# A change to a kernel

A Trainium2 kernel in Tile. Each change is traced through the code before it is run; then its result is given, and at the end why.

## The inputs

From the reference program:

~~~python
D_MODEL = 1024
BATCH = 1
SEQ = 512
DEPTH = 1
GRID_W = 64
D_MIX = 256
N_BRANCH = 4
EPS = 1e-6
HY_ORDER = 2
HY_SHORT = 3
HY_BANDS = 16
HY_EMB = 2 * HY_BANDS + 1
HY_FFN = 64
HY_TARGET = 1e-2
HY_FAST_DECAY = 0.3
HY_SLOW_DECAY = 1.5
FN_GROUPS = 4
MLA_HEADS = 4
MLA_NOPE = 64
MLA_ROPE = 32
MLA_V = 64
MLA_Q_RANK = 256
MLA_KV_RANK = 128
ROPE_THETA = 10000.0
Q_BLOCK = 128
NA_HEADS = 4
NA_HEAD_DIM = D_MIX // NA_HEADS
NA_WIN_R = 8
NA_WIN_C = 16
N_EXPERTS = 16
EC_CAPACITY_FACTOR = 2
D_FF_EXPERT = 1024
PLE_DIM = 256
HY_COLS = 3 * D_MIX
FN_COLS = D_MIX
NA_COLS = 3 * D_MIX
GATE_COLS = N_BRANCH * D_MODEL
IN_SIZES = (HY_COLS, FN_COLS, MLA_Q_RANK, MLA_KV_RANK, MLA_ROPE, NA_COLS, GATE_COLS)
IN_COLS = sum(IN_SIZES)
kernel_name = "hybrid_hyena_fnet_mla_natten_ec_moe_encoder"
~~~

The reference program's inputs, by name, type and shape:

~~~text
x: float32 [1, 512, 1024]
p: float32 [1, 1, 512, 256]
norm1_g: float32 [1, 1024]
w_in: float32 [1, 1024, 6304]
b_gate: float32 [1, 4096]
hy_conv_w: float32 [1, 3, 768]
hy_conv_b: float32 [1, 768]
hf_w1: float32 [1, 33, 64]
hf_b1: float32 [1, 64]
hf_freq: float32 [1, 2, 64]
hf_w2: float32 [1, 64, 64]
hf_b2: float32 [1, 64]
hf_w3: float32 [1, 64, 1024]
hy_skip: float32 [1, 2, 256]
q_norm_g: float32 [1, 256]
w_uq: float32 [1, 256, 384]
kv_norm_g: float32 [1, 128]
w_ukv: float32 [1, 128, 512]
rpb: float32 [1, 4, 15, 31]
w_br: float32 [1, 4, 256, 1024]
w_out: float32 [1, 1024, 1024]
norm2_g: float32 [1, 1024]
w_router: float32 [1, 1024, 16]
w_e_gate: float32 [1, 16, 1024, 1024]
w_e_up: float32 [1, 16, 1024, 1024]
w_e_down: float32 [1, 16, 1024, 1024]
norm3_g: float32 [1, 1024]
w_ple_gate: float32 [1, 1024, 1024]
w_ple_proj: float32 [1, 256, 1024]
final_g: float32 [1024]
~~~

## The kernel

This version passes the check below. Parts that the changes do not touch are left out, as marked.

~~~python
import math
from contextlib import ExitStack, contextmanager
import numpy as np
import concourse.bass as bass
from concourse import mybir
F32 = mybir.dt.float32
F32R = mybir.dt.float32r
I32 = mybir.dt.int32
U32 = mybir.dt.uint32
AF = mybir.ActivationFunctionType
ALU = mybir.AluOpType
AX = mybir.AxisListType
PSUM = bass.MemoryType.PSUM
DRAM = bass.MemoryType.DRAM
D = 1024
T = 512
R, C = 8, 64
NE, CAP = 16, 64
EPS = 1e-6
NEG = -1.0e30
TWO_PI_1 = 6.28125
TWO_PI_2 = float(np.float32(2 * math.pi - 6.28125))
TWO_PI_3 = float(np.float32(2 * math.pi - 6.28125 - float(np.float32(2 * math.pi - 6.28125))))
MAGIC = 12582912.0
PI_CLAMP = 3.1415925
TP = np.arange(T)
NAT = (TP % R) * C + TP // R
PAR = np.array([r * C + 2 * c2 + par for par in range(2) for c2 in range(32) for r in range(8)])
NW = 18
BIG = 10
HEAP = 26
MB = 11
EP = 9
NP = 14
LP = 100
FN = (2, 4)
XW = (0, 3)
SQP = (0, 2)
LB, LS, LC = 100, 0, 100
JOBS = {0: [("b", LB, 1), ("b", LB, 2)], 1: [("s", LS, 0), ("b", LB, 3)], 2: [("c", LC, 0)], 3: [("s", LS, 1)], 4: [("c", LC, 1)], 5: [("s", LS, 2)], 6: [("c", LC, 2)], 7: [("s", LS, 3)], 8: [("c", LC, 3)], 9: [("s", LS, 4)], 10: [("c", LC, 4)], 11: [("s", LS, 5)], 12: [("c", LC, 5)], 13: [("s", LS, 6)], }
KS = 4
SOLO = (14, 15)
TPOOL = 1
NB0 = 1
SM = {}
def _smalls_layout():
    off = 0
    for name, n in (("g1", 8), ("bg", 32), ("cw0", 6), ("cw1", 6), ("cw2", 6), ("cb", 6), ("sk", 4), ("qg", 2),
                    ("kg", 1), ("g3", 8), ("g2", 8), ("fr0", 1), ("fr1", 1), ("fb1", 1), ("fb2", 1)):
        SM[name] = (off, n)
        off += n
    return off
NSM = _smalls_layout()
def shape_constants():
# ... lines 55 to 78 left out
    c["c_rope"] = np.stack([np.tile(co, (4, 1)), np.tile(si, (4, 1))], axis=1)
# ... lines 80 to 87 left out
    wb = win.copy()
    wb[0] = 0.0
# ... lines 90 to 98 left out
        masks.append(np.repeat(np.where(ok, 0.0, NEG), 8, axis=1))
# ... lines 100 to 102 left out
    c["c_nat"] = np.tile(NAT[None, :], (128, 1))
    return {k: np.ascontiguousarray(v, dtype=np.float32) for k, v in c.items()}
def layouts(inp):
# ... lines 106 to 136 left out
    def put(name, v):
        off, n = SM[name]
        v = np.asarray(v).reshape(n, -1).T
        sm[:v.shape[0], off:off + n] = v
# ... lines 141 to 150 left out
    put("fr0", a["hf_freq"][0, 0])
    put("fr1", a["hf_freq"][0, 1])
    put("fb1", a["hf_b1"][0])
    put("fb2", a["hf_b2"][0])
    o["sm"] = sm
    o["hf_w1"] = a["hf_w1"][0]
# ... lines 157 to 171 left out
def body(tc, nc, A, out, dbg=None, stop=None):
    with ExitStack() as ctx:
        _body(ctx, tc, nc, A, out, dbg or {}, stop)
def _body(ctx, tc, nc, A, out, dbg, stop):
    act, dve, pool, pe, sp = nc.scalar, nc.vector, nc.gpsimd, nc.tensor, nc.sync
    def tap(name, ap, idx=None):
        if name in dbg:
            sp.dma_start(dbg[name] if idx is None else dbg[name][idx], ap)
    p0 = ctx.enter_context(tc.tile_pool(name="p0", bufs=1))
    dram = ctx.enter_context(tc.tile_pool(name="dram", bufs=1, space=DRAM))
    psum = ctx.enter_context(tc.tile_pool(name="psum", bufs=1, space=PSUM))
    NBANK = {"mm": 2, "pj": 1, "y": 1, "b": 2, "t": 2}
    def ps(tag):
        return psum.tile([128, 512], F32, name=f"ps_{tag}", tag=tag, bufs=NBANK[tag])
    sm = p0.tile([128, NSM], F32, name="sm")
    act.dma_start(sm, A["sm"])
    ident = p0.tile([128, 128], F32, name="ident")
    ones = p0.tile([128, 1], F32, name="ones")
    dve.memset(ones, 1.0)
    rfil = p0.tile([128, 4], F32, name="rfil")
    tiny = ctx.enter_context(tc.tile_pool(name="tiny", bufs=1))
    rbs = p0.tile([128, 512], F32, name="rbs")
    def S(name, i=0):
        o, n = SM[name]
        return sm[:, o + i:o + i + 1]
    hbg = p0.tile([128, 32], F32, name="hbg")
    dve.tensor_scalar(hbg, sm[:, SM["bg"][0]:SM["bg"][0] + 32], 0.5, None, op0=ALU.mult)
    def small(n, tag, dt=F32, bufs=8):
        return tiny.tile([128, 16], dt, name=tag, tag=tag, bufs=bufs)[:, :n]
    def rows(ap, b):
        return bass.AP(tensor=ap.tensor, offset=ap.offset + b * 16 * D, ap=[[D, 16], [C * D, 8], [1, D]])
    def rstd(v, scale, out=None, tag="r"):
        n = v.shape[1]
        ve = small(n, tag + "v", bufs=2)
        dve.tensor_scalar(ve, v, scale, EPS, op0=ALU.mult, op1=ALU.add)
        i = small(n, tag + "i", I32, bufs=2)
        dve.tensor_scalar(i, ve.bitcast(I32), 1, None, op0=ALU.arith_shift_right)
        dve.tensor_scalar(i, i, -1.0, 1597463007.0, op0=ALU.mult, op1=ALU.add)
        y = i.bitcast(F32)
        t = small(n, tag + "t", bufs=2)
        for it in range(3):
            dve.tensor_mul(t, y, y)
            dve.scalar_tensor_tensor(t, t, -0.5, ve, op0=ALU.mult, op1=ALU.mult)
            if it == 2:
                y2 = out if out is not None else small(n, tag + "o", bufs=2)
            else:
                y2 = y
            dve.scalar_tensor_tensor(y2, t, 1.5, y, op0=ALU.add, op1=ALU.mult)
            y = y2
        return y
    def row_bcast(r, tag="b"):
        p = ps(tag)
        for b in range(4):
            pe.matmul(p[:, b * 128:(b + 1) * 128], r[:, b:b + 1].to_broadcast([128, 128]), ident,
                      start=True, stop=True)
        return p
    ring = ctx.enter_context(tc.tile_pool(name="ring", bufs=6))
    mpool = ctx.enter_context(tc.tile_pool(name="mp", bufs=1))
    def MT(name, dt=F32):
        return mpool.tile([128, 512], dt, name=name, tag="m", bufs=MB)
    def YT(name, dt=F32R):
        return mpool.tile([128, 512], dt, name=name, tag="y", bufs=8)
    ctxL = ctx.enter_context(ExitStack())
    ctxR = ctx.enter_context(ExitStack())
    hpool = ctxL.enter_context(tc.tile_pool(name="hT", bufs=1))
    wsp = ctxL.enter_context(tc.tile_pool(name="wsplit", bufs=2))
    gp = ctxL.enter_context(tc.tile_pool(name="gp", bufs=1))
    rb = ctxL.enter_context(tc.tile_pool(name="rb", bufs=4))
    ctxB = ctxR.enter_context(ExitStack())
    pin = ctxB.enter_context(tc.tile_pool(name="pin", bufs=8, side="right"))
    heap = ctxB.enter_context(tc.tile_pool(name="heap", bufs=HEAP, side="right"))
    def H(name, dt=F32):
        return heap.tile([128, 512], dt, name=name, tag="h")
    def PIN(name):
        return pin.tile([128, 512], F32, name=name, tag="p")
    def U_():
        return gp.tile([128, 528], F32, name="U", tag="U", bufs=2)
    wq = {}
    def wload(key, src):
        t = ring.tile([128, 1024], F32, name="w", tag="w")
        sp.dma_start(t, src)
        wq[key] = t
    def wsplit(key):
        raw = wq.pop(key)
        hi = wsp.tile([128, 1024], F32R, name="whi", tag="whi")
        act.copy(hi, raw)
        lo = wsp.tile([128, 1024], F32R, name="wlo", tag="wlo")
        dve.tensor_sub(lo, raw, hi.bitcast(F32))
        return hi, lo
    def split(name, v, alloc=H, eng=dve):
        n, w = v.shape
        hi = (YT if name == "ht" else alloc)(name + "h", F32R)[0:n, 0:w]
        lo = (YT if name == "P" else MT if name == "M" else alloc)(name + "l", F32R)[0:n, 0:w]
        act.copy(hi, v)
        eng.tensor_sub(lo, v, hi.bitcast(F32))
        return hi, lo
    def mms(p, w, ws, m, ms, start, stop):
        mm3(p, w[0][:, ws], w[1][:, ws], m[0][:, ms], m[1][:, ms], start, stop)
    act.dma_start(ident, A["c_id"])
    zt = H("zt")
    act.dma_start(zt[0:33], A["c_z"])
    w1 = H("w1")
    act.dma_start(w1[0:33, 0:64], A["hf_w1"])
    act.dma_start(w1[0:64, 64:128], A["hf_w2"])
    hhi = [hpool.tile([128, 512], F32R, name=f"hhi{k}") for k in range(8)]
    hlo = [hpool.tile([128, 512], F32R, name=f"hlo{k}") for k in range(8)]
    xt_ = []
    for i in range(4):
        t = ring.tile([128, 1024], F32, name="w", tag="w")
        sp.dma_start(t.rearrange("p (k t) -> p k t", k=2), A["xT"][:, 2 * i:2 * i + 2])
        if i in XW:
            wload(XW.index(i), A["w_in"][XW.index(i)])
        xt_.append(t)
    w01 = []
    for k in range(8):
        x = xt_[k // 2][:, (k % 2) * 512:(k % 2 + 1) * 512]
        act.activation(hhi[k], x, AF.Copy, scale=S("g1", k))
        dve.scalar_tensor_tensor(hlo[k], x, S("g1", k), hhi[k].bitcast(F32), op0=ALU.mult, op1=ALU.subtract)
        if k == 1:
            w01.append(wsplit(0))
    w01.append(wsplit(1))
    sq = None
    for k in range(8):
        x = xt_[k // 2][:, (k % 2) * 512:(k % 2 + 1) * 512]
        s2 = H("sq")
        if k in SQP:
            pool.tensor_mul(s2, x, x)
        else:
            act.activation(s2, x, AF.Square)
        if sq is None:
            sq = s2
        else:
            dve.tensor_add(sq, sq, s2)
    w3 = [H("w3a"), H("w3b")]
    for o in range(2):
        sp.dma_start(w3[o][0:64], A["hf_w3"][:, o * 512:(o + 1) * 512])
    win = []
    for i in range(4):
        t = YT("win", F32)
        sp.dma_start(t, A["c_win"][:, i])
        win.append(t)
    wload(2, A["w_in"][2])
    ht = []
    for i in range(4):
        t = H("ht")
        sp.dma_start(t, A["c_ht"][i])
        ht.append(t)
    for m in range(3, 6):
        wload(m, A["w_in"][m])
    p = ps("t")
    for b in range(4):
        pe.matmul(p[:, b:b + 1], sq[:, b * 128:(b + 1) * 128], ones, start=True, stop=True)
    act.copy(rbs, row_bcast(rstd(p[:, 0:4], 1.0 / D)))
    def sin_layer(p, fr, fb):
        a = H("sa")[0:64]
        dve.tensor_scalar(a, p, S(fb)[0:64], S(fr)[0:64], op0=ALU.add, op1=ALU.mult)
        k = H("sk")[0:64]
        dve.tensor_scalar(k, a, 1.0 / (2 * math.pi), MAGIC, op0=ALU.mult, op1=ALU.add)
        dve.tensor_scalar(k, k, MAGIC, None, op0=ALU.subtract)
        for c in (TWO_PI_1, TWO_PI_2, TWO_PI_3):
            dve.scalar_tensor_tensor(a, k, -c, a, op0=ALU.mult, op1=ALU.add)
        dve.tensor_scalar(a, a, PI_CLAMP, -PI_CLAMP, op0=ALU.min, op1=ALU.max)
        act.activation(a, a, AF.Sin)
        return a
    def mm3(p, whi, wlo, mhi, mlo, start, stop):
        pe.matmul(p, whi, mhi, start=start, stop=False)
        pe.matmul(p, whi, mlo, start=False, stop=False)
        pe.matmul(p, wlo, mhi, start=False, stop=stop)
    def proj(whi, wlo):
        p = ps("mm")
        for k in range(8):
            s = slice(k * 128, (k + 1) * 128)
            mm3(p, whi[:, s], wlo[:, s], hhi[k], hlo[k], k == 0, k == 7)
        return p
    def proj_in(m, dst, view=None):
        p = proj(*(w01[m] if m < 2 else wsplit(m)))
        if view is None:
            dve.tensor_mul(dst, p, rbs)
        else:
            dve.tensor_mul(view(dst), p.rearrange("p (c a r) -> p a c r", a=2, r=8),
                           rbs.rearrange("p (c a r) -> p a c r", a=2, r=8))
    UC = []
    for m in range(6):
        U = U_()
        dve.memset(U[:, 0:1], 0.0)
        dve.memset(U[:, 527:528], 0.0)
        proj_in(m, U[:, 8:520])
        dve.tensor_copy(U[:, 1:8], U[:, 512:519])
        dve.tensor_copy(U[:, 520:527], U[:, 9:16])
        t1 = H("c1")
        act.activation(t1, U[:, 8:520], AF.Identity, bias=S("cb", m), scale=S("cw1", m))
        dve.scalar_tensor_tensor(t1, U[:, 0:512], S("cw0", m), t1, op0=ALU.mult, op1=ALU.add)
        uc = H("uc")
        ov = uc.rearrange("p (a c r) -> p a c r", a=2, r=8)
        u2 = U[:, 16:528].rearrange("p (c a r) -> p a c r", a=2, r=8)
        t2 = t1.rearrange("p (c a r) -> p a c r", a=2, r=8)
        for par in range(2):
            dve.scalar_tensor_tensor(ov[:, par], u2[:, par], S("cw2", m), t2[:, par], op0=ALU.mult, op1=ALU.add)
        tap("uc", uc, m)
        UC.append(uc)
        if m == FN[0]:
            p = ps("b")
            pe.matmul(p[0:64], w1[0:33, 0:64], zt[0:33], start=True, stop=True)
            h1 = sin_layer(p[0:64], "fr0", "fb1")
        if m == FN[1]:
            p = ps("b")
            pe.matmul(p[0:64], w1[0:64, 64:128], h1, start=True, stop=True)
            h2 = sin_layer(p[0:64], "fr1", "fb2")
    ht = [split("ht", t) for t in ht]
    Pt, Mt = [], []
    prs = ps("t")
    for i in range(4):
        fb = []
        for o in range(2):
            p = ps("b")
            pe.matmul(p, h2[:, i * 128:(i + 1) * 128], w3[o][0:64], start=True, stop=True)
            f = H("fb")
            dve.tensor_mul(f, p, win[i])
            fb.append(f)
        P_, M_, Q_ = H("P"), H("M"), H("Q")
        for o in range(2):
            s = slice(o * 256, (o + 1) * 256)
            dve.tensor_add(P_[:, s], fb[o][:, 0:256], fb[o][:, 256:512])
            dve.tensor_sub(M_[:, s], fb[o][:, 0:256], fb[o][:, 256:512])
            act.activation(fb[o], fb[o], AF.Square)
            pool.tensor_add(Q_[:, s], fb[o][:, 0:256], fb[o][:, 256:512])
        Pt.append(split("P", P_, eng=dve))
        Mt.append(split("M", M_, eng=dve))
        for j in range(4):
            pe.matmul(prs[:, i * 4 + j:i * 4 + j + 1], Q_[:, j * 128:(j + 1) * 128], ones, start=True, stop=True)
    q4 = small(16, "q4", bufs=1)
    act.copy(q4, prs[:, 0:16])
    rq = small(4, "rq", bufs=1)
    dve.tensor_reduce(rq, q4.rearrange("p (i j) -> p j i", i=4), axis=AX.X, op=ALU.add)
    rstd(rq, 1.0, out=rfil)
    tap("rfil", rfil)
    KR, KI = [], []
    for fc in range(2):
        fs = slice(fc * 128, (fc + 1) * 128)
        fi = slice(256 + fc * 128, 256 + (fc + 1) * 128)
        for src, sl, dst in ((Pt, fs, KR), (Mt, fi, KI)):
            pr = []
            for par in (1, 0):
                p = ps("b")
                for j in range(2):
                    mms(p, ht[par * 2 + j], sl, src[par * 2 + j], slice(0, 512), j == 0, j == 1)
                if par:
                    od = H("od")
                    act.copy(od, p)
            kk = [MT("K0"), MT("K1")]
            dve.tensor_add(kk[0], p, od)
            dve.tensor_sub(kk[1], p, od)
            dst.append(kk)
    if stop == "filter":
        return
    hi_t = []
    for fc in range(2):
        r = []
        for tab in range(2):
            t = H("hi")
            sp.dma_start(t, A["c_hi"][fc, :, tab])
            r.append(t)
        hi_t.append(r)
    def long_conv(z, o):
        zt = []
        for par in range(2):
            p = ps("t")
            for j in range(2):
                for c in range(2):
                    pe.transpose(p[:, j * 256 + c * 128:j * 256 + (c + 1) * 128],
                                 z[c][:, par * 256 + j * 128:par * 256 + (j + 1) * 128], ident)
            zt.append(split("zt", p))
        Aq, Wq = [], []
        for fc in range(2):
            zz = []
            for tab in range(2):
                sl = slice(tab * 256 + fc * 128, tab * 256 + (fc + 1) * 128)
                p = ps("b")
                for par in range(2):
                    for j in range(2):
                        mms(p[:, par * 256:(par + 1) * 256], ht[par * 2 + j], sl, zt[par],
                            slice(j * 256, (j + 1) * 256), j == 0, j == 1)
                od = H("od")
                act.copy(od[:, 0:256], p[:, 256:512])
                q = H("ZZ")
                dve.tensor_add(q[:, 0:256], p[:, 0:256], od[:, 0:256])
                dve.tensor_sub(q[:, 256:512], p[:, 0:256], od[:, 0:256])
                zz.append(q)
            zr, zi = zz
            s = slice(o * 256, (o + 1) * 256)
            y, m1 = H("yy"), H("m1")
            for h in range(2):
                hs = slice(h * 256, (h + 1) * 256)
                kr, ki = KR[fc][h][:, s], KI[fc][h][:, s]
                dve.tensor_mul(y[:, hs], zr[:, hs], kr)
                dve.tensor_mul(m1[:, hs], zi[:, hs], ki)
                dve.tensor_mul(zr[:, hs], zr[:, hs], ki)
                dve.tensor_mul(zi[:, hs], zi[:, hs], kr)
            dve.tensor_sub(y, y, m1)
            dve.tensor_add(zr, zr, zi)
            a_, w_ = H("AA"), H("WW")
            for t, v in ((a_, y), (w_, zr)):
                dve.tensor_add(t[:, 0:256], v[:, 0:256], v[:, 256:512])
                dve.tensor_sub(t[:, 256:512], v[:, 0:256], v[:, 256:512])
            Aq.append(a_)
            Wq.append(w_)
        res = []
        for c in range(2):
            p = ps("b")
            for par in range(2):
                n = 0
                for fc in range(2):
                    for tab, src in ((0, Aq), (1, Wq)):
                        pe.matmul(p[:, par * 256:(par + 1) * 256],
                                  src[fc][:, par * 256 + c * 128:par * 256 + (c + 1) * 128],
                                  hi_t[fc][tab][:, par * 256:(par + 1) * 256], start=n == 0, stop=n == 3)
                        n += 1
            t = H("cv")
            act.activation(t, p, AF.Identity, bias=0.0, scale=rfil[:, o * 2 + c:o * 2 + c + 1])
            dve.scalar_tensor_tensor(t, z[c], S("sk", o * 2 + c), t, op0=ALU.mult, op1=ALU.add)
            res.append(t)
        return res
    Y = {}
    @contextmanager
    def later(n):
        c = tc.cur_priority
        tc.cur_priority = c + n
        yield
        if not n:
            return
        tc.cur_priority = c
    def put_y(n, c, t):
        if "y" in dbg:
            t2 = H("ytap")
            act.copy(t2, t)
            tap("y", t2, n * 2 + c)
        hi = YT("yh")
        act.copy(hi, t)
        lo = YT("yl")
        dve.tensor_sub(lo, t, hi.bitcast(F32))
        Y[n, c] = hi, lo
    z = UC[4:6]
    cv = long_conv(z, 0)
    z = []
    for c in range(2):
        t = H("z1")
        dve.tensor_mul(t, cv[c], UC[c])
        z.append(t)
    cv = long_conv(z, 1)
    for c in range(2):
        t = H("yt")
        dve.tensor_mul(t.rearrange("p (c a r) -> p a c r", a=2, r=8),
                       cv[c].rearrange("p (a c r) -> p a c r", a=2, r=8),
                       UC[2 + c].rearrange("p (a c r) -> p a c r", a=2, r=8))
        put_y(0, c, t)
    M = [MT(f"M{d}") for d in range(8)]
    first = [True] * 8
    def gates(n):
        wbr = []
        for d in range(8):
            wload(("g", n, d), A["w_in"][18 + n * 8 + d])
            t = rb.tile([128, 256], F32, name="wb", tag="wb")
            sp.dma_start(t, A["w_br"][n * 8 + d])
            wbr.append(t)
        for d in range(8):
            bh = rb.tile([128, 256], F32R, name="bh", tag="bh", bufs=2)
            act.copy(bh, wbr[d])
            bl = rb.tile([128, 256], F32R, name="bl", tag="bl", bufs=2)
            dve.tensor_sub(bl, wbr[d], bh.bitcast(F32))
            p = proj(*wsplit(("g", n, d)))
            g = gp.tile([128, 512], F32, name="sg", tag="sg", bufs=3)
            dve.tensor_mul(g, p, rbs)
            act.activation(g, g, AF.Tanh, bias=hbg[:, n * 8 + d:n * 8 + d + 1], scale=0.5)
            q = ps("pj")
            for c in range(2):
                s = slice(c * 128, (c + 1) * 128)
                mm3(q, bh[:, s], bl[:, s], Y[n, c][0], Y[n, c][1], c == 0, c == 1)
            if first[d]:
                dve.scalar_tensor_tensor(M[d], g, 1.0, q, op0=ALU.add, op1=ALU.mult)
                first[d] = False
            else:
                dve.scalar_tensor_tensor(g, g, 1.0, q, op0=ALU.add, op1=ALU.mult)
                dve.tensor_add(M[d], M[d], g)
    if stop == "hyena":
        return
    for m in range(12, 18):
        wload(m, A["w_in"][m])
    rpb = [H("rpb0"), H("rpb1")]
    for i in range(2):
        sp.dma_start(rpb[i].rearrange("p (h m) -> p h m", h=2), A["rpb"][:, 2 * i:2 * i + 2])
    mk = [H("mk0"), H("mk1")]
    sp.dma_start(mk[0][:, 0:448], A["c_mask"][:, 0:448])
    sp.dma_start(mk[1][:, 0:192], A["c_mask"][:, 448:640])
    BM = {}
    for typ, (m0, nk, mt, mo) in enumerate(((64, 192, 0, 0), (0, 256, 0, 192), (0, 192, 1, 0))):
        for pair in range(2):
            t = H("BM")
            for hh in range(2):
                pool.tensor_add(t[:, hh * nk:(hh + 1) * nk], rpb[pair][:, hh * 256 + m0:hh * 256 + m0 + nk],
                                mk[mt][:, mo:mo + nk])
            BM[typ, pair] = t
    na = []
    for i in range(6):
        t = PIN("na")
        proj_in(12 + i, t)
        na.append(t)
    vch = []
    p = ps("t")
    vt = H("vch")
    for c in range(2):
        pe.transpose(p[:, c * 128:(c + 1) * 128], na[4 + c][:, 0:128], ident)
        pe.transpose(p[:, 256 + c * 128:256 + (c + 1) * 128], na[4 + c][:, 384:512], ident)
    act.copy(vt[0:64, 0:256], p[0:64, 0:256])
    act.copy(vt[64:128, 0:256], p[64:128, 256:512])
    vch.append(vt[:, 0:256])
    for i in range(1, 4):
        p = ps("t")
        vt = H("vch")
        for c in range(2):
            pe.transpose(p[:, c * 128:(c + 1) * 128], na[4 + c][:, 128 * i - 64:128 * i + 64], ident)
        act.copy(vt[:, 0:256], p[:, 0:256])
        vch.append(vt[:, 0:256])
    KB = ((0, 24, 0), (8, 32, 1), (24, 32, 1), (40, 24, 2))
    PIECES = (((0, 64, 0, 0), (64, 192, 1, 0)), ((0, 128, 1, 0), (128, 256, 2, 0)),
              ((0, 128, 2, 0), (128, 256, 3, 0)), ((0, 128, 3, 0), (128, 192, 0, 64)))
    for pair in range(2):
        py = ps("y")
        for b in range(4):
            k0, nkc, typ = KB[b]
            nk = nkc * 8
            if b % 2 == 0:
                pb = [ps("b"), ps("b")]
                for bb in (b, b + 1):
                    kk0, kn = KB[bb][0] * 8, KB[bb][1] * 8
                    for hh in range(2):
                        hs = slice(hh * 64, (hh + 1) * 64)
                        pe.matmul(pb[hh][:, (bb % 2) * 256:(bb % 2) * 256 + kn],
                                  na[pair][hs, bb * 128:(bb + 1) * 128],
                                  na[2 + pair][hs, kk0:kk0 + kn], start=True, stop=True)
            s = H("s")
            sv = s[:, 0:2 * nk].rearrange("p (h k) -> p h k", h=2)
            for hh in range(2):
                dve.scalar_tensor_tensor(sv[:, hh], pb[hh][:, (b % 2) * 256:(b % 2) * 256 + nk], 0.125,
                                         BM[typ, pair][:, hh * nk:(hh + 1) * nk], op0=ALU.mult, op1=ALU.add)
            mx, nm, sm_, ri = small(2, "nmx", bufs=4), small(2, "nnm", bufs=4), small(2, "nsm", bufs=4), small(2, "nri", bufs=4)
            dve.reduce_max(mx, sv, axis=AX.X)
            dve.tensor_scalar(nm, mx, -1.0, None, op0=ALU.mult)
            for hh in range(2):
                act.activation(sv[:, hh], sv[:, hh], AF.Exp, bias=nm[:, hh:hh + 1], accum_out=sm_[:, hh:hh + 1])
            dve.reciprocal(ri, sm_)
            for hh in range(2):
                dve.tensor_scalar(sv[:, hh], sv[:, hh], ri[:, hh:hh + 1], None, op0=ALU.mult)
            pt = ps("t")
            PTt = H("PTn")
            for i, (a0, a1, vc, ro) in enumerate(PIECES[b]):
                n = a1 - a0
                for hh in range(2):
                    o = i * 256 + hh * 128
                    pe.transpose(pt[0:ro + n, o:o + 128], sv[:, hh, a0 - ro:a1], ident)
                act.copy(PTt[ro:ro + n, i * 256:(i + 1) * 256], pt[ro:ro + n, i * 256:(i + 1) * 256])
            for i, (a0, a1, vc, ro) in enumerate(PIECES[b]):
                n = a1 - a0
                for hh in range(2):
                    o = i * 256 + hh * 128
                    pe.matmul(py[hh * 64:(hh + 1) * 64, b * 128:(b + 1) * 128],
                              vch[vc][ro:ro + n, pair * 128 + hh * 64:pair * 128 + (hh + 1) * 64],
                              PTt[ro:ro + n, o:o + 128], start=i == 0, stop=i == 1)
        put_y(3, pair, py)
    gates(0)
    if stop == "na":
        return
    for m in range(8, 12):
        wload(m, A["w_in"][m])
    rope = []
    for i in range(2):
        t = H("rope")
        sp.dma_start(t, A["c_rope"][:, i])
        rope.append(t)
    wuq = []
    for k in range(2):
        t = H("wuq")
        sp.dma_start(t, A["w_uq"][:, k])
        wuq.append(split("wuq", t))
    wukv = H("wukv")
    sp.dma_start(wukv, A["w_ukv"])
    wukv = split("wukv", wukv)
    cs_, sq_ = [], []
    for i in range(3):
        t = PIN("cq")
        proj_in(8 + i, t)
        s = PIN("sq")
        act.activation(s, t, AF.Square)
        cs_.append(t)
        sq_.append(s)
    p = ps("t")
    for b in range(4):
        s = slice(b * 128, (b + 1) * 128)
        pe.matmul(p[:, b:b + 1], sq_[0][:, s], ones, start=True, stop=False)
        pe.matmul(p[:, b:b + 1], sq_[1][:, s], ones, start=False, stop=True)
        pe.matmul(p[:, 4 + b:5 + b], sq_[2][:, s], ones, start=True, stop=True)
    rq_ = rstd(p[:, 0:4], 1.0 / 256, tag="q")
    rk_ = rstd(p[:, 4:8], 1.0 / 128, tag="k")
    cn = []
    pq = row_bcast(rq_)
    for i in range(2):
        t = H("cn")
        dve.scalar_tensor_tensor(t, cs_[i], S("qg", i), pq, op0=ALU.mult, op1=ALU.mult)
        cn.append(split("cn", t))
    pk = row_bcast(rk_)
    t = H("cn")
    dve.scalar_tensor_tensor(t, cs_[2], S("kg"), pk, op0=ALU.mult, op1=ALU.mult)
    cn.append(split("cn", t))
    every = slice(0, 512)
    p = PIN("kpe")
    proj_in(11, p)
    kr1, kr2 = H("kr1"), H("kr2")
# ... lines 688 to 695 left out
    for m in range(4):
        p = ps("b")
        for k in range(2):
            mms(p, wuq[k], slice(m * 128, (m + 1) * 128), cn[k], every, k == 0, k == 1)
        if m < 2:
            act.copy(qT[2 * m][0:64], p[0:64])
# ... lines 702 to 709 left out
    for m in range(2):
        p = ps("b")
        mms(p, wukv, slice(m * 128, (m + 1) * 128), cn[2], every, True, True)
        act.copy(kT[2 * m][0:64], p[0:64])
        act.copy(kT[2 * m + 1][0:64], p[64:128])
    V = [H("V0"), H("V1")]
    for i in range(2):
        p = ps("b")
        for j in range(2):
            b = 2 * i + j
            mms(p[:, j * 256:(j + 1) * 256], cn[2], slice(b * 128, (b + 1) * 128), wukv, slice(256, 512), True, True)
        act.copy(V[i], p)
    sc = 96.0 ** -0.5
    for pair in range(2):
        PT = {}
        for hh in range(2):
            h = 2 * pair + hh
            q_, k_ = split("qT", qT[h][0:96], eng=dve), split("kT", kT[h][0:96], eng=dve)
            Pq = []
            for b in range(4):
                p = ps("b")
                mms(p, q_, slice(b * 128, (b + 1) * 128), k_, slice(0, 512), True, True)
                mx = small(1, "mmx", bufs=4)
                dve.reduce_max(mx, p, axis=AX.X)
# ... lines 734 to 762 left out
    for i in range(4):
        t = H("ft")
        sp.dma_start(t, A["c_ft"][i])
        ft.append(split("ft", t))
    c64 = H("c64")
    sp.dma_start(c64[:, 0:256], A["c_c64"])
# ... lines 769 to 773 left out
    uk = []
    for par in range(2):
        p = ps("t")
        for j in range(2):
            for c in range(2):
                pe.transpose(p[:, j * 256 + c * 128:j * 256 + (c + 1) * 128],
                             ut[c][:, par * 256 + j * 128:par * 256 + (j + 1) * 128], ident)
        uk.append(split("uk", p))
    for c in range(2):
        e = [H("eC"), H("eS")]
        for par in range(2):
            p = ps("b")
            for j in range(2):
                mms(p, uk[par], slice(j * 256 + c * 128, j * 256 + (c + 1) * 128), ft[par * 2 + j], slice(0, 512),
                    j == 0, j == 1)
            act.copy(e[0][:, par * 256:(par + 1) * 256], p[:, 0:256])
            act.copy(e[1][:, par * 256:(par + 1) * 256], p[:, 256:512])
        p = ps("b")
        pe.matmul(p, c64[:, 0:128], e[0], start=True, stop=False)
        pe.matmul(p, c64[:, 128:256], e[1], start=False, stop=True)
        xo = H("xo")
        act.copy(xo[:, 0:256], p[:, 256:512])
# ... lines 796 to 803 left out
    xr = ctx.enter_context(tc.tile_pool(name="xr", bufs=1, side="right", reuse_waits="tile"))
    X = [xr.tile([128, D], F32, name=f"X{b}") for b in range(4)]
    nat = xr.tile([128, T], F32, name="nat")
    ia = xr.tile([128, 32], F32, name="ia")
    iap = xr.tile([128, 8], F32, name="iap")
    ii = xr.tile([128, 16], I32, name="ii")
    wr = xr.tile([128, 8, 16], F32, name="wr")
    wo = ctxR.enter_context(tc.tile_pool(name="wo", bufs=8, side="right", reuse_waits="tile"))
    def load_out(half):
        r_ = []
        for kp in range(4):
            wload("o", A["w_out"][half * 4 + kp])
            raw = wq.pop("o")
            for kk in range(2):
                r = raw[:, kk * 512:(kk + 1) * 512]
                hi = wo.tile([128, 512], F32R, name="woh", tag="woh")
                act.copy(hi, r)
                lo = wo.tile([128, 512], F32R, name="wol", tag="wol")
# ... lines 822 to 832 left out
    xl = ctx.enter_context(tc.tile_pool(name="xl", bufs=1, reuse_waits="tile"))
    def XH(name, dt=F32):
        return xl.tile([128, 512], dt, name=name, tag="x", bufs=8)
    xT = [[XH("xT"), XH("xT")] for b in range(4)]
    xe = xl.tile([128, D], F32, name="xe")
    grow = xl.tile([128, D], F32, name="grow")
    same = xl.tile([128, 64], F32, name="same")
    one = xl.tile([128, 128], F32, name="one")
    e6 = [xl.tile([128, 64], F32, name=f"e6{i}") for i in range(2)]
    WG = [xl.tile([128, D], F32, name=f"WG{k}") for k in range(8)]
    zp = ctx.enter_context(tc.tile_pool(name="zp", bufs=5, reuse_waits="tile"))
    h2d = dram.tile([T, D], F32, name="h2d")
    ppd = dram.tile([T, D], F32, name="ppd")
    def ZT(name):
        return zp.tile([128, D], F32, name=name, tag="z")
    pT = ZT("pT")
    wpp = [ZT("wpp") for k in range(2)]
    def bcast_row(t, ap):
        act.dma_start(t, bass.AP(tensor=ap.tensor, offset=ap.offset, ap=[[0, 128], [1, D]]))
    MG = []
    for d in range(8):
        hi = YT(f"Mh{d}")
        act.activation(hi, M[d], AF.Copy, scale=0.5)
# ... lines 856 to 868 left out
    lgw = [xl.tile([128, 64], F32, name=f"lgw{i}") for i in range(2)]
# ... lines 870 to 875 left out
    def sumsq(t, acc, junk):
        act.activation(junk, t, AF.Square, accum_out=acc)
    def half_row(ap, b, h):
        r = rows(ap, b)
        return bass.AP(tensor=r.tensor, offset=r.offset + h * 512, ap=[*r.ap[:-1], [1, 512]])
    def project(b):
        for h in range(2):
            q = ps(("pj", "y")[h])
            for k in range(2):
                pe.matmul(q, pT[:, k * 512 + b * 128:k * 512 + (b + 1) * 128],
                          wpp[k][:, h * 512:(h + 1) * 512], start=k == 0, stop=k == 1)
            st = MT("st")
            act.activation(st, q, AF.Copy, scale=0.5)
            sp.dma_start(half_row(ppd[:], b, h), st)
# ... lines 890 to 892 left out
            p = ps("mm")
# ... lines 894 to 933 left out
    big = ctx.enter_context(tc.tile_pool(name="big", bufs=BIG, side="right", reuse_waits="tile"))
# ... lines 935 to 960 left out
    pv = p[:, 0:32].rearrange("p (a e) -> p a e", a=2)
    pe.matmul(pv, one, tv[:, :, 1, :], start=True, stop=True)
    m = xe[:, 704:720]
    dve.tensor_tensor(m, tv[:, 1, 0], pv[:, 1], op=ALU.is_ge)
# ... lines 965 to 969 left out
    dve.tensor_copy(ii, ia[:, 0:16])
    for par in range(2):
        r = slice(par * 64, (par + 1) * 64)
        dve.tensor_copy(iap[r], ia[r, 0:16].rearrange("p (a b) -> p a b", b=2)[:, :, par])
    tap("ia", ia)
    for b in range(4):
        h2 = ZT("h2")
        dve.scalar_tensor_tensor(h2, X[b], r2[:, b:b + 1], grow, op0=ALU.mult, op1=ALU.mult)
        act.dma_start(rows(h2d[:], b), h2)
    Z = [ZT(f"Z{b}") for b in range(2)]
    dst = [small(1, f"dst{i}", bufs=1) for i in range(2)]
# ... lines 981 to 985 left out
    for k in range(8):
        sp.dma_start(WG[k], A["w_ple_gate"][k])
        act.activation(WG[k], WG[k], AF.Copy, scale=S("g3", k))
    def parts(hi, lo, v, eng=dve):
        act.copy(hi, v)
        eng.tensor_sub(lo, v, hi.bitcast(F32))
    def xparts(b):
        r_ = []
        for i in range(2):
            r_.append((MT("xTh", F32R), YT("xTl")))
            parts(*r_[i], xT[b][i], pool)
        return r_
    nsplit = 0
    def gsplit(k, h, eng=dve):
        nonlocal nsplit
        hi, lo = gh_[nsplit % 2], gl_[nsplit % 2]
        nsplit += 1
        parts(hi, lo, WG[k][:, h * 512:(h + 1) * 512], eng)
        return hi, lo
    def base(i):
        bp, h = divmod(i, 2)
        p = [ps("b"), ps("b")]
        for k in range(8):
            gh, gl = gsplit(k, h, pool)
            for j in range(2):
                hi, lo = xps[2 * bp + j][k // 4]
                t = slice((k % 4) * 128, (k % 4 + 1) * 128)
                mm3(p[j], hi[:, t], lo[:, t], gh, gl, k == 0, k == 7)
        for j in range(2):
            act.copy(Z[2 * bp + j][:, h * 512:(h + 1) * 512], p[j])
# ... lines 1016 to 1027 left out
    def wtile(src):
        nonlocal n_w
        n_w += 1
        if n_w % (BIG + 6) < 6:
            t = ring.tile([128, 1024], F32, name="w", tag="w")
        else:
            t = big.tile([128, 1024], F32, name="w2", tag="w2")
        if src is not None:
            sp.dma_start(t, src)
        return t
    ys = [MT("ys"), MT("ys")]
    sg = XH("sg")
# ... lines 1040 to 1042 left out
    def fetch(e):
        r = slice((e % 2) * 64, (e % 2 + 1) * 64)
        g = pool.indirect_dma_start(out=xe[r], out_offset=None, in_=h2d[:],
                                in_offset=bass.IndirectOffsetOnAxis(ap=ii[0:64, e:e + 1], axis=0))
        p = ps("t")
        for k in range(8):
            pe.transpose(p[:, k * 64:(k + 1) * 64], xe[r, k * 128:(k + 1) * 128], ident[r, r])
        act.copy(xts[e % 2].rearrange("p a b -> p (a b)"), p)
        return g
# ... lines 1052 to 1059 left out
        g, u = ps("mm"), ps("mm")
# ... lines 1061 to 1068 left out
    def paired(y, lt, w, k0=0, k1=8):
        for k in range(k0, k1):
            for h in range(2):
                pe.matmul(y[h * 64:(h + 1) * 64], lt[:, k % 4, k // 4, :], w[k][:, h * 512:(h + 1) * 512],
                          start=k == 0, stop=k == 7)
# ... lines 1074 to 1086 left out
    def scatter(s_, hi, lo, add):
        for b in range(4):
            for h in range(2):
                p = ps("b")
                t = s_[:, b * 128:(b + 1) * 128]
                pe.matmul(p, t, hi[h], start=True, stop=False)
                pe.matmul(p, t, lo[h], start=False, stop=True)
                s = slice(h * 512, (h + 1) * 512)
                dve.tensor_add(add[b][:, s], add[b][:, s], p)
# ... lines 1096 to 1108 left out
    def correct():
        sel, yTh, yTl = rowsT.pop(0)
        ch, cl = [[MT("ch", F32R) for h in range(2)] for i in range(2)]
        for h in range(2):
            c = ps("pj")
            for k in range(8):
                gh, gl = gsplit(k, h)
                t = slice((k % 4) * 128, (k % 4 + 1) * 128)
                mm3(c, yTh[k // 4][:, t], yTl[k // 4][:, t], gh, gl, k == 0, k == 7)
            parts(ch[h], cl[h], c)
        scatter(sel, ch, cl, Z)
    def embed():
        for b in range(4):
            for h in range(2):
                pool.dma_start(pp[b][h], half_row(ppd[:], b, h))
        for i in range(2):
            pool.indirect_dma_start(out=ppg[i], out_offset=None, in_=ppd[:].rearrange("t (h d) -> (t h) d", h=2),
                                    in_offset=bass.IndirectOffsetOnAxis(ap=dsti[i], axis=0))
        for i in range(2):
# ... lines 1128 to 1131 left out
        for i, e in enumerate(SOLO):
            v = p[:, i * 64:(i + 1) * 64]
            pe.matmul(v, ia[0:64, e:e + 1].to_broadcast([64, 128]), ident[0:64, 0:64], start=True, stop=True)
            dve.tensor_scalar(e6[i], v, iap[:, 6:7], None, op0=ALU.is_equal)
        dve.tensor_scalar(same, p[:, 64:128], ia[:, 14:15], None, op0=ALU.is_equal)
# ... lines 1137 to 1152 left out
    def spread_rows(m, y, t):
        q = ps("b")
        for h in range(2):
            pe.matmul(q[h * 64:(h + 1) * 64], m[h], y[h], start=True, stop=True)
        dve.tensor_add(t, t, q)
    def row_rstd(v, tag, junk):
        a = small(1, tag + "a", bufs=2)
        sumsq(v, a, junk)
        q = ps("t")
        pe.matmul(q[:, 0:1], one, a, start=True, stop=True)
        return rstd(q[:, 0:1], 1.0 / D, tag=tag)
    def finish_start(x_, xgT, junk):
        p = ps("t")
        for k in range(4):
            pe.transpose(p[:, k * 128:(k + 1) * 128], x_[:, k * 128:(k + 1) * 128], ident)
        act.copy(xgT, p)
        r = row_rstd(x_, "u", junk)
        dve.tensor_scalar(r, r, 0.5, None, op0=ALU.mult)
        return r
    def finish_gate(c, xgT, k0, k1):
        paired(c, xgT.rearrange("p (a b c) -> p a b c", a=4, b=2), WG, k0, k1)
    def finish_end(i, x_, c, r, zg, junk):
        act.activation(zg, c, AF.Tanh, scale=r)
        dve.scalar_tensor_tensor(zg, zg, 1.0, ppg[i], op0=ALU.add, op1=ALU.mult)
        dve.tensor_add(x_, x_, zg)
        r = row_rstd(x_, "w", junk)
        dve.scalar_tensor_tensor(x_, x_, r, fin, op0=ALU.mult, op1=ALU.mult)
    fetch(0)
    for e in range(NP):
# ... lines 1182 to 1186 left out
        down(e, wd)
        for job, n, a_ in JOBS.get(e, ()):
            with later(n):
                {"b": base, "s": spread, "c": lambda j: correct()}[job](a_)
        if e == EP:
            pp = [[YT("PP", F32) for i in range(2)] for b in range(2)] + [
# ... lines 1193 to 1222 left out
    c15 = ps("mm")
# ... lines 1224 to 1253 left out
    for i in range(2):
        pool.indirect_dma_start(out=out.rearrange("t (h d) -> (t h) d", h=2),
                                out_offset=bass.IndirectOffsetOnAxis(ap=dsti[i], axis=0), in_=xg[i], in_offset=None)
_OUT = "out_0_dram"
def kernel(**inputs):
# ... lines 1259 to 1263 left out
    for name, v in layouts(inputs).items():
        key = f"in_{name}_dram"
        arrays[key] = v
        aps[name] = nc.dram_tensor(key, v.shape, mybir.dt.from_np(v.dtype), kind="ExternalInput").ap()
    out = nc.dram_tensor(_OUT, (T, D), F32, kind="ExternalOutput").ap()
# ... lines 1269 to 1273 left out
~~~

## The check

Each version is built for the chip and then run in the instruction-level simulator with its race detector on. The run must end, and the outputs must be finite and agree with the reference within bounds. A version can fail by a data race, a semaphore race, a deadlock, NaN or inf, wrong values, a read of memory that it has not written, or a refusal by the build. The simulator fills memory that was never written with NaN and refuses most reads of bytes that still belong to an earlier tile. Tile gives a tile its slot at its first write; tiles of one tag take their slots in the order in which the code first writes them, while other ready work may be reordered; a deadlock over slots is found when the kernel is built.

## Change 1, to the kernel above

~~~diff
--- before.py
+++ after.py
@@ -376,7 +376,8 @@
         if m == FN[1]:
             p = ps("b")
             pe.matmul(p[0:64], w1[0:64, 64:128], h1, start=True, stop=True)
-            h2 = sin_layer(p[0:64], "fr1", "fb2")
+            h2 = split("h2", sin_layer(p[0:64], "fr1", "fb2"))
+            w3 = [split("w3", w3[o][0:64]) for o in range(2)]
     ht = [split("ht", t) for t in ht]
     Pt, Mt = [], []
     prs = ps("t")
@@ -384,7 +385,7 @@
         fb = []
         for o in range(2):
             p = ps("b")
-            pe.matmul(p, h2[:, i * 128:(i + 1) * 128], w3[o][0:64], start=True, stop=True)
+            mms(p, h2, slice(i * 128, (i + 1) * 128), w3[o], slice(0, 512), True, True)
             f = H("fb")
             dve.tensor_mul(f, p, win[i])
             fb.append(f)
@@ -430,7 +431,7 @@
         for tab in range(2):
             t = H("hi")
             sp.dma_start(t, A["c_hi"][fc, :, tab])
-            r.append(t)
+            r.append(split("hi", t, eng=pool))
         hi_t.append(r)
     def long_conv(z, o):
         zt = []
@@ -473,8 +474,8 @@
             for t, v in ((a_, y), (w_, zr)):
                 dve.tensor_add(t[:, 0:256], v[:, 0:256], v[:, 256:512])
                 dve.tensor_sub(t[:, 256:512], v[:, 0:256], v[:, 256:512])
-            Aq.append(a_)
-            Wq.append(w_)
+            Aq.append(split("A", a_, eng=dve))
+            Wq.append(split("W", w_, eng=dve))
         res = []
         for c in range(2):
             p = ps("b")
@@ -482,9 +483,9 @@
                 n = 0
                 for fc in range(2):
                     for tab, src in ((0, Aq), (1, Wq)):
-                        pe.matmul(p[:, par * 256:(par + 1) * 256],
-                                  src[fc][:, par * 256 + c * 128:par * 256 + (c + 1) * 128],
-                                  hi_t[fc][tab][:, par * 256:(par + 1) * 256], start=n == 0, stop=n == 3)
+                        mms(p[:, par * 256:(par + 1) * 256],
+                            src[fc], slice(par * 256 + c * 128, par * 256 + (c + 1) * 128),
+                            hi_t[fc][tab], slice(par * 256, (par + 1) * 256), n == 0, n == 3)
                         n += 1
             t = H("cv")
             act.activation(t, p, AF.Identity, bias=0.0, scale=rfil[:, o * 2 + c:o * 2 + c + 1])
~~~

### Trace

1. The diff, hunk by hunk.
 - Hunk 1 (m == FN[1] = 4): `h2` becomes a pair from `split("h2", ...)`, and `w3` becomes two pairs from `split("w3", w3[o][0:64])`. Six new `heap` tiles (tag "h").
 - Hunk 2: the filter matmul becomes `mms(p, h2, ..., w3[o], slice(0, 512), True, True)`, three matmuls into a "b" bank.
 - Hunk 3: each of the four `hi` tables becomes `split("hi", t, eng=pool)`, a pair of heap tiles.
 - Hunk 4: `a_` and `w_` are split, giving four retained heap tiles per `fc` instead of two.
 - Hunk 5: the inverse matmul becomes `mms` with `n == 0`, `n == 3`.

2. Names and shapes in hunk 1. In `w3 = [split("w3", w3[o][0:64]) for o in range(2)]` the right side is evaluated before the rebinding, so both trips read the raw tiles that `sp.dma_start(w3[o][0:64], ...)` filled. `split` takes `n, w = 64, 512` and slices `[0:64, 0:512]`, so hi and lo are fully written over the rows that are read. `sin_layer` returns 64 rows of 512. No unwritten byte is read.

3. Where does `split` allocate? `hi = (YT if name == "ht" else alloc)(...)` and `lo = (YT if name == "P" else MT if name == "M" else alloc)(...)`. The names "h2", "w3", "hi", "A" and "W" match none of these, so both halves come from `H`. Everything turns on `HEAP = 26`. For "ht", hi is in tag "y" and lo in heap. For "P" and "M", hi is in heap.

4. Operands in hunks 2, 3 and 5. `mms` slices `w[0][:, ws]`: 64 rows by 128 columns against 64 rows by 512, into 128x512 fp32, which is one bank. The GpSimd subtract reads two SBUF tiles and writes SBUF. The Trainium skill's "PSUM — Partial Sum Buffer" page bars GpSimd only from PSUM, and none is touched here. In hunk 5 start is set only on the first of 12 matmuls per `par`, and the `par` = 0 group is finished before the `par` = 1 group clears the bits. The accumulation is sound.

5. Heap count up to the filter loop. At m = 4, after the splits, with the raw tiles still held: w3a, w3b (2), raw ht (4), UC0..4 (5), the `sa` tile at most (1), the h2 pair (2), the w3 pairs (4) = 18. After m = 5 and `ht = [split("ht", t) ...]`: UC 6, ht lo 4, h2 2, w3 4 = 16. `zt`, `w1`, `h1` and the raw tiles have had their last reads.

6. Filter loop: does it exceed 26? Each trip takes fb0, fb1, P, M, Q and keeps Ph and Mh.
 - i = 0: 16 + 5 = 21.
 - i = 2: 16 + 4 kept = 20, and Q makes 25. Before Ph is written both fb tiles have been read for the last time, so Ph makes 24.
 - i = 3: 22 at the start. A plain sum of 22 + 5 gives 27. But the matmuls of this trip are the last readers of h2 and of both w3 pairs, and they come before `dve.tensor_mul(f, p, win[i])` for o = 1. So six slots can come back before P: 6 + 4 + 6 + 5 = 21 at Q.
 The worst value is 25, so the loop fits.

7. Spectrum of the filter: UC 6, ht lo 4, Ph 4, Mh 4 = 18, with one `od` at a time. Afterwards Ph and Mh are dead and 10 remain: UC 6 and ht lo 4.

8. The tables: each `t = H("hi")` is raw until its split, then two tiles stay. On the fourth: 10 + 6 + 3 = 19. After it: 10 + 8 = 18. The old code had 14 here.

9. `long_conv(z, 0)`, entry. `zt.append(split("zt", p))` twice adds 4: 22 live. Which of these can leave before `fc` = 1 is done?
 - UC4, UC5 are `z`, read at `dve.scalar_tensor_tensor(t, z[c], ...)` at the end. UC0, UC1 are read in `dve.tensor_mul(t, cv[c], UC[c])`, and UC2, UC3 after the second convolution.
 - The ht lo tiles are read for `fc` = 1 and in the second call.
 - The zt pairs are read by the matmuls of `fc` = 1.
 - The eight hi tiles are read in the final loop over `c`.
 None can leave, so the base is a firm 22.

10. `fc` = 0, slot by slot.
 - tab 0: od 23, q 24, and od leaves: 23.
 - tab 1: od 24, q 25, and od leaves: 24.
 - y 25, m1 26. Full but legal. m1 leaves after `dve.tensor_sub(y, y, m1)`, and zi after `dve.tensor_add(zr, zr, zi)`: 24 (base, zr, y).
 - a_ 25, y leaves: 24. w_ 25, zr leaves: 24 (base, a_, w_).
 - `split("A", a_)`: Ah 25, Al 26, and a_ leaves: 25.
 - `split("W", w_)`: Wh takes slot 26. Wl is then needed by `eng.tensor_sub(lo, v, hi.bitcast(F32))`, which reads w_ and Wh itself.
 Live at that point: 22 + w_, Ah, Al, Wh = 26, and Wl would be the 27th.

11. Can anything free a slot for Wl? w_ leaves only after this very subtract. Ah, Al and Wh leave only after the inverse matmuls, which come after Wl and need it. The base leaves only after `fc` = 1 or later. First writes within tag "h" follow code order, so no later heap tile can be passed ahead to bring the readers forward. The wait closes on itself.

12. Is this a margin of one that an early release might dissolve? At `fc` = 1 the live set would be base 22 plus Ah, Al, Wh, Wl = 26 before anything new. `od = H("od")` for tab 0 is the 27th, while the tab 1 matmuls still read both zt pairs. The trip would then also need a q for each tab. The shortage repeats more deeply, so no schedule escapes.

13. Cross-check against the passing version: base 6 + 4 + 4 + 4 = 18. At `fc` = 1: 18 + AA, WW = 20, then zr, zi, y, m1 = 24. That fits in 26, so the counting method agrees with the code that runs.

14. Remaining places. Tags "y" and "m" gain no tile, and the heap pool keeps its 26 buffers, so SBUF space does not grow. The left-out parts lie after this point or in helpers outside this path, so the finding does not rest on them.

15. Weighing. Operands, start flags, written bytes and the filter loop hold. The heap demand in `long_conv` passes 26 at Wl in the first `fc` trip and again at `od` in the second, on every order. Slots are resolved while the kernel is built, so this should be met before any value is computed. The expected failure is a slot deadlock in tag "h".

Verdict before the run: it deadlocks (chance of passing: 3 in 100).

### Result

The version deadlocked.

~~~text
DeadlockException: Deadlock detected!
Tile bh_1818 (needed by I-1819, InstTensorCopy from kernel.py::539) is waiting for a slot of tag 'bh' (without tag= or offset=, a tile's tag is its name) of pool 'rb' (bufs=2); all of that tag's slots are held by bh_1730, bh_1774.
Tile wb_1724 (needed by I-1725, InstDMACopy from kernel.py::535) is waiting for a slot of tag 'wb' (without tag= or offset=, a tile's tag is its name) of pool 'rb' (bufs=4); all of that tag's slots are held by wb_1708, wb_1712, wb_1716, wb_1720.
Tile Wl_928 (needed by I-930, InstTensorTensor from kernel.py::266) is waiting for a slot of tag 'h' of pool 'heap' (bufs=26); all of that tag's slots are held by Ah_861, Ah_923, Al_862, Al_924, WW_918, Wh_865, Wh_927, Wl_866, hih_767, hih_773, hih_779, hih_785, hil_768, hil_774, hil_780, hil_786, htl_510, htl_514, htl_518, htl_522, uc_269, uc_306, uc_347, uc_400, uc_441, uc_506.
Tile sg_1895 (needed by I-1896, InstTensorTensor from kernel.py::544) is waiting for a slot of tag 'sg' (without tag= or offset=, a tile's tag is its name) of pool 'gp' (bufs=3); all of that tag's slots are held by sg_1763, sg_1807, sg_1851.
Tile ps_mm_1958 (needed by I-1959, InstMatmult from kernel.py::337) is waiting for a slot of tag 'mm' of pool 'psum' (bufs=2); all of that tag's slots are held by ps_mm_1870, ps_mm_1914.
Tile whi_2042 (needed by I-2043, InstTensorCopy from kernel.py::257) is waiting for a slot of tag 'whi' (without tag= or offset=, a tile's tag is its name) of pool 'wsplit' (bufs=2); all of that tag's slots are held by whi_1954, whi_1998.
Tile w_2801 (needed by I-2802, InstDMACopy from kernel.py::252) is waiting for a slot of tag 'w' (without tag= or offset=, a tile's tag is its name) of pool 'ring' (bufs=6); all of that tag's slots are held by w_1726, w_2082, w_2084, w_2086, w_2088, w_2797.
If the tiles on a line above must be live at the same time, raise bufs= for their tag or give some of them another tag.
[cut]
~~~

## Trying a fix

Wl_928, tag 'h' (bufs=26), is the lo of `w_` (WW_918) at `fc` = 1, not the `fc` = 0 request that steps 10 and 11 blamed. The holders are uc 6, htl 4, hi pairs 8, the first trip's Ah, Al, Wh and Wl, then Ah_923, Al_924, Wh_927 and WW_918: 26. No zt appears: its `fc` = 1 readers need only the two "b" banks, so they ran ahead, against step 9. WW waits for Wl's write; the pairs wait for the inverse matmuls. The change's `split("W", ...)` set it off. A repair must supply one slot. Tag "y" holds four ht hi halves of eight here; win and Pl are dead, so `alloc=YT` takes both W halves and leaves SBUF unchanged. The other lines lie downstream; the message is cut.

~~~diff
--- before.py
+++ after.py
@@ -476,5 +476,5 @@
                 dve.tensor_sub(t[:, 256:512], v[:, 0:256], v[:, 256:512])
             Aq.append(split("A", a_, eng=dve))
-            Wq.append(split("W", w_, eng=dve))
+            Wq.append(split("W", w_, alloc=YT, eng=dve))
         res = []
         for c in range(2):
~~~

At `fc` = 1 the heap holds 18 plus Ah and Al; zr, zi, y and m1 bring it to 24, and the later split of A also reaches 24. Tag "y" becomes exactly full: four ht hi and four W halves. The second call's halves wait for the first inverse, and `put_y` for the second, both earlier in the chain. No buffer is added. The remaining risk is a later fault in the part of the kernel not yet reached. Chance of passing: 88 in 100.

The patched version passed the check.

The pass bears out that the slot shortage is gone: every split stays, and with both W halves in tag "y" the rest of the build and the outputs hold too; the patched version was not run on a chip. The patch cures the fault for the check. It gives up no part of the change, only the spare room in tag "y" during the convolutions.

## Why change 1 failed

The rule is the one stated with the check: tiles of one tag are first written in code order, so no later heap tile could go ahead of the blocked one, and its slot had to come from a tile whose last read did not depend on it. Before the change one raw `hi` tile per table and one raw `a_` and `w_` per trip stayed live; with zt dead, the second trip needed 14 + 2 + 4 = 20 of 26 at m1.

On a chip. The build stops while the instructions are being ordered, so no program exists and nothing reaches a chip.

The trace in hindsight. The forecast of a deadlock was right, and so was its kind of cause: a Wl as the 27th heap tile. The trip was wrong.
Step 6, "Before Ph is written both fb tiles have been read for the last time": nothing makes Ph's `act.copy(hi, v)` wait until the GpSimd additions into Q that read the fb tiles have finished, so Ph may make up to 26, above the stated worst value of 25. The loop still fits.
Step 9, "None can leave": the zt pairs can, once the `fc` = 1 forward matmuls have run, and they return four slots.
Steps 10 and 11, "Live at that point: 22" and "The wait closes on itself": `Wl_866` was placed.
Step 12, "`od = H("od")` for tab 0 is the 27th": it is the 23rd, 18 + 4 + 1. "No schedule escapes" holds only for the second trip's Wl.
Step 13, "zr, zi, y, m1 = 24": 20, since zt is dead by then.
Step 15, "Wl in the first `fc` trip and again at `od` in the second": only Wl in the second trip.

To carry over. When a change makes more tiles of one tag live at once, count the slots at each first write, in every loop trip. Before calling a tile held, check whether its last readers need only other resources, such as free PSUM banks, and can run ahead of the blocked write.
